# A change to a kernel

A Trainium2 kernel in raw Bass. Each change is traced through the code before it is run; then its result is given, and at the end why.

## The inputs

From the reference program:

~~~python
D_MODEL = 1024
BATCH = 1
SEQ = 512
DEPTH = 2
GRID_W = 64
CTX_LEN = 256
N_MIXERS = 2
N_GLA_LAYERS = (DEPTH + 1) // 2
N_MLA_LAYERS = DEPTH // 2
EPS = 1e-6
GLA_HEADS = 4
GLA_DK = D_MODEL // 2 // GLA_HEADS
GLA_DV = D_MODEL // GLA_HEADS
GLA_GATE_RANK = 16
GLA_GATE_NORMALIZER = 16.0
GLA_CHUNK = 64
GLA_IN = 2 * GLA_HEADS * GLA_DK + 2 * GLA_HEADS * GLA_DV
MLA_HEADS = 8
MLA_NOPE = 128
MLA_ROPE = 64
MLA_QK = MLA_NOPE + MLA_ROPE
MLA_V = 128
MLA_Q_RANK = 384
MLA_KV_RANK = 256
MLA_DOWN = MLA_Q_RANK + MLA_KV_RANK + MLA_ROPE
ROPE_THETA = 10000.0
ROPE_FREQS = MLA_ROPE // 4
Q_BLOCK = 128
D_FF = 2816
CONV_W = 3
HEAD_DIM = 64
SWA_Q_HEADS = 8
SWA_KV_HEADS = 2
WINDOW = 128
BLOCK = 128
DIFF_HEADS = 4
DIFF_QK_DIM = 64
DIFF_V_DIM = 2 * DIFF_QK_DIM
D_FF_2 = ((8 * D_MODEL // 3 + 127) // 128) * 128
CONV_WIDTH = 3
NEG = -1e30
SWA_Q = SWA_Q_HEADS * HEAD_DIM
SWA_KV = SWA_KV_HEADS * HEAD_DIM
DIFF_Q = DIFF_HEADS * 2 * DIFF_QK_DIM
DIFF_V = DIFF_HEADS * DIFF_V_DIM
def setup_inputs(seed=0):
    out = dict(first_inputs(seed))
    for name, value in second_inputs(seed + 1).items():
        if name != "x":
            out[name + "_2"] = value
    return out
def setup_inputs(seed=0):
    import zlib
    import numpy as np
    out = dict(_drawn_inputs(seed))
    spreads = {}
    factors = {'gla_gate_b': 4.126,
     'gla_out_norm': 4.358,
     'mla_q_lora_norm': 8.0,
     'mla_kv_lora_norm': 3.168,
     'mla_q_norm': 8.0,
     'mla_k_norm': 8.0,
     'ffn_conv_b': 3.029,
     'qn_a_2': 8.0,
     'kn_a_2': 8.0,
     'sink_2': 8.0,
     'qn_b_2': 5.516,
     'kn_b_2': 5.922,
     'lk2_2': 4.175,
     'subln_2': 3.916,
     'g_ffn_2': 3.25,
     'conv_b_2': 4.673}
    for name, (base, spread) in spreads.items():
        noise = np.random.default_rng([zlib.crc32(name.encode()), seed]).standard_normal(out[name].shape)
        drawn = base * np.exp(spread * noise) if base else spread * noise
        out[name] = __import__('jax').numpy.asarray(drawn.astype(out[name].dtype))
    for name, factor in factors.items():
        out[name] = (out[name] * factor).astype(out[name].dtype)
    return out
~~~

## The kernel

This version passes the check below. Parts that the changes do not touch are left out, as marked.

~~~python
from contextlib import ExitStack
import numpy as np
import concourse.bass as bass
from concourse import mybir
F32 = mybir.dt.float32
F32R = mybir.dt.float32r
I32 = mybir.dt.int32
ALU = mybir.AluOpType
ACT = mybir.ActivationFunctionType
AX = mybir.AxisListType
P = 128
D = 1024
DT = D // P
NX, NC_ = 512, 256
NT = NX + NC_
SEG_X, SEG_C = (0, NX), (NX, NT)
ALL, ONLY_X = (SEG_X, SEG_C), (SEG_X,)
# ... lines 18 to 24 left out
GH = 4
# ... lines 26 to 34 left out
FFN_T = (33, 135)
# ... lines 36 to 39 left out
C_ID, C_ONE, C_BLK, C_LAM, C_SEL, C_FIX = 0, 128, 256, 384, 390, 392
# ... lines 41 to 82 left out
        self.sems, self.n, self.passed = sems, {k: 0 for k in sems}, []
    def at(self, name, lag=0, on=None):
        v = self.n[name] - lag
        return (self.sems[on or name], v) if v > 0 else None
    def next(self, name, by=1):
        self.n[name] += by
        return self.at(name)
# ... lines 90 to 195 left out
def mla_specs(QN0, QR0, MK0, MV0):
    s = [dict(kind="norm", latent="q", k=3, dmas=2, segs=ONLY_X, half=True, dim=64, gain="qn_rope",
              dst=QR0 + j * NX, rope=QR0 + j * NX) for j in range(4)]
    s += [dict(kind="norm", latent="q", k=3, dmas=1, segs=ONLY_X, half=False, dim=P, gain="qn_nope",
               dst=QN0 + h * NX) for h in range(8)]
    s += [dict(kind="norm", latent="kv", k=2, dmas=1, segs=ALL, half=False, dim=P, gain="kn_nope",
               dst=MK0 + h * NT) for h in range(8)]
    s += [dict(kind="turn", latent="kv", k=2, dmas=1, segs=ALL, dst=MV0 + h * P, pitch=D) for h in range(8)]
    return s
def second_specs(QA0, KA0, VA0, QB0, KB0, VB0):
    def normed(dst, gain, dmas=1):
        return dict(kind="norm", k=8, dmas=dmas, segs=ONLY_X, half=True, dim=64, gain=gain, dst=dst, rope=dst)
    def turned(dst, pitch):
        return dict(kind="turn", k=8, dmas=1, segs=ONLY_X, dst=dst, pitch=pitch)
# ... lines 210 to 215 left out
def build(nc, A, out):
    ctx = ExitStack()
    with ctx:
# ... lines 219 to 228 left out
        T = sb("temps", [P, 6, NT])
        SQSUM = sb("square_sum", [P, NT])
        CF = sb("fixed_constants", [P, C_FIX])
# ... lines 232 to 235 left out
        ADA_IN = sb("modulation_weights", [P, 1024])
# ... lines 237 to 245 left out
        def v_(name, i=0, n=1):
            return VT[:, col[name] + i:col[name] + i + n]
# ... lines 248 to 263 left out
        PS = ctx.enter_context(nc.psum_tensor("psum", [P, 8, 512], F32))
        PSF = PS[:, :, :].rearrange("p b n -> p (b n)")
# ... lines 266 to 268 left out
        def pair(q):
            return PSF[:, q * 1024 + 128:q * 1024 + 128 + NT]
        def flat(q):
            return PSF[:, q * 1024:q * 1024 + NT]
        def pieces(segs):
# ... lines 274 to 277 left out
            return ((0, HALF), (HALF, HALF)) if segs is ALL else ((0, NX),)
        def width(segs):
            return NT if segs is ALL else NX
        def lin_at(t, segs, slots, upper=0):
            if segs is SHIFTED or segs is SHIFTED_X:
# ... lines 283 to 289 stand in the diff
        def raw(t):
            return RAW[:, PLACE[t]:PLACE[t] + ROWS[t] * P]
# ... lines 292 to 295 left out
        def f_(start, size):
            return AF[:, start:start + size]
        def r_(start, size):
            return AR[:, start:start + size]
# ... lines 300 to 332 left out
        names = """setup_dma x_in0 x_in1 x_in2 x_in3 x_in4 x_in5 x_in6 x_in7 pc_dma w_in0 w_in1 w_in2 w_in3 w_in4 w_in5 ada_in0 ada_in1 ada_in2 ada_in3 ada_in4 ada_in5 ada_in6 ada_in7 rows_in rows_silu block_in0 block_in1 block_in2 block_in3 late_in0 late_in1 out_dma w2_dma
# ... lines 334 to 340 stand in the diff
        sems = {n: ctx.enter_context(nc.semaphore(n)) for n in names}
        def conv_col(kind, l, tap, part, half, i):
            if kind == 1:
                return v_("conv_w", l * 132 + tap * 44 + part * FT + half * FH + i)
            return v_("conv_w2", l * 66 + tap * FT + half * FH + i)
        def bias_col(kind, l, part, half, i):
            if kind == 1:
                return v_("conv_b", l * 44 + part * FT + half * FH + i)
            return v_("conv_b2", l * 22 + half * FH + i)
# ... lines 350 to 364 left out
        def r_tile(h, v):
# ... lines 366 to 373 stand in the diff
            return AF[:, W0 + (h % 2 * 8 + 6) * NT:W0 + (h % 2 * 8 + 8) * NT].rearrange("p (a n) -> p a n", a=2)[:, :, NT // 2:NT]
        GATED = [T[:, 2, :], ADA_IN[:, 0:NT]]
        STATE = [T[:, 3, 0:512], SQSUM[:, 0:512]]
        LATENTS = ((3, NX, LC0, 384, CNQ0), (2, NT, LC0 + 3 * NX, 256, CN0), (1, NT, LC0 + 3 * NX + 2 * NT, 64, None))
        E1 = [T[:, 2 + n, :] for n in range(4)]
        KV_ROOT, KPE_ROOT, KPE_SQ = (f_(a, NT) for a in (6144, 9216, 8448))
# ... lines 380 to 388 left out
        MLA_ROPES, ROPES, ROPE_LAG = 5, 13, 4
# ... lines 390 to 406 left out
        def _(sp):
            C = Counts(sems)
            def load(t):
                if FREED[t] > 0:
                    sp.wait_ge(sems["lin_done"], FREED[t])
# ... lines 412 to 432 left out
            sp.dma_start(f_(C_ROWS[0], 2048), A["c_rows"]).then_inc(*C.out("rows_in", 16))
# ... lines 434 to 438 left out
            for t in range(4, N_TILES):
# ... lines 440 to 443 left out
                if t == FFN_T[0] + 3:
                    sp.dma_start(f_(C_ROWS[1], 2048), A["c_rows"]).then_inc(*C.out("rows_in", 16))
                if 0 <= t - FFN_T[0] - FFN_LEAD < FFN_BLOCKS:
                    load_block(MIX_BLOCKS + t - FFN_T[0] - FFN_LEAD)
                if t == GLA_OUT + 4:
                    sp.wait_ge(*C.next("o_done", GH))
# ... lines 450 to 454 left out
            for m in range(DT):
                sp.wait_ge(*C.next("free_v"))
# ... lines 457 to 459 left out
        def _(pool):
            C = Counts(sems)
            pool.dma_start(CF[:, :], const[:, 0:C_FIX]).then_inc(*C.out("setup_dma", 16))
            def swap_rows(to, dst, landed):
                for row in range(2):
                    pool.dma_start(to[row:P:2, :], AF[1 - row:P:2, dst:dst + NX]).then_inc(*C.out(landed, 16))
            def swap(dst, made, turned):
                pool.wait_ge(sems["tail_made"], made)
                if turned >= 2:
                    pool.wait_ge(sems["rope_made"], turned)
# ... lines 470 to 476 left out
            for l in range(2):
                turned = 4 + ROPES * l
# ... lines 479 to 483 left out
        def _(pe):
            C = Counts(sems)
            ident, ones, blk = CF[:, C_ID:C_ID + P], CF[:, C_ONE:C_ONE + P], CF[:, C_BLK:C_BLK + P]
            mm = pe.matmul
            def linear(n, segs, hi, lo, free, slots, ready=None, between=None, upper=0, inside=None):
                tiles = range(C.n["lin_done"], C.n["lin_done"] + n)
                for t in tiles:
                    if inside is None:
                        pe.wait_ge(sems["w_lo"], t + 1)
                    wait(pe, C.at(free, lag=slots - 1))
                    C.n[free] += 1
                n_k = ROWS[tiles[0]]
                for k in range(n_k):
# ... lines 497 to 499 left out
                    for t in tiles:
                        if inside is not None and k == 0:
                            pe.wait_ge(sems["w_lo"], t + 1)
                        for a, (w, x) in enumerate(((w_hi(t), hi), (w_hi(t), lo), (w_lo(t), hi))):
                            for s, m in pieces(segs):
                                last = mm(lin_at(t, segs, slots, upper)[:, s:s + m], w[:, c], x(k, s, m),
                                          start=(k == 0 and a == 0), stop=(k == n_k - 1 and a == 2))
                        if k == n_k - 1:
                            last.then_inc(*C.out("lin_done"))
                        if inside is not None:
                            inside(k, t)
                    if between is not None:
                        between(k)
            def progress(name, n):
                base = C.n[name]
# ... lines 515 to 521 stand in the diff
                pe.wait_ge(*C.next("res_sq", 8))
                for s, n in pieces(segs):
                    last = mm(dst[:, s:s + n], ones, T[:, 5, s:s + n], start=False, stop=True)
# ... lines 525 to 563 left out
            def turn_v(s, behind):
                pe.wait_ge(*C.at("free_a", lag=behind))
# ... lines 566 to 570 left out
            def decays(h):
                wait(pe, C.at("kt_made"))
                def part(d, a, n):
                    return mm(work(d)[:, a:a + n], AF[64 * d:64 * d + 32, W2_0 + h * P:W2_0 + (h + 1) * P],
                              AF[64 * d:64 * d + 32, Z1_0 + a:Z1_0 + a + n], start=True, stop=True)
                part(0, 512, 256).then_inc(*C.out("z_shared"))
                part(0, 0, 512).then_inc(*C.out("z_done"))
                part(1, 256, 512)
                pe.wait_ge(*C.at("z_shared"))
                part(1, 0, 256).then_inc(*C.out("z_done"))
            for m in range(2, 24):
                linear(1, ALL, hi, lo, "free_a", 2)
                if 9 <= m <= 16:
                    turn_v((m - 1) % 2, 1)
                if m == 18:
                    pe.wait_ge(*C.at("vt_done"))
                    pe.wait_ge(*C.next("w2_dma", 16))
                    decays(0)
# ... lines 589 to 594 stand in the diff
                        last = pe.transpose(work(d)[:, t * P:(t + 1) * P], gla_tile(h, 4 + d)[:, t * P:(t + 1) * P], ident)
                last.then_inc(*C.out("kt_done"))
            def turn_out(h, free):
                pe.wait_ge(*free)
# ... lines 599 to 605 stand in the diff
                C.n["o_taken"] += 2
                q, k, ks = lambda d: queries(h, d), lambda d: keys(h, d), lambda d: gla_tile(h, 6 + d)
                def at(d, t):
                    return PS[:, d, t * P:(t + 1) * P] if t < 4 else PS[:, 2, d * 256 + (t - 4) * P:d * 256 + (t - 3) * P]
                for n, group in enumerate((((0, t) for t in range(4)), ((1, t) for t in range(4)), ((d, t) for t in (4, 5) for d in range(2)))):
# ... lines 611 to 616 left out
                    for d, t in group:
                        late = t * P + 64 * (1 - d)
# ... lines 619 to 624 stand in the diff
                def added(j):
                    for d in range(2):
# ... lines 627 to 629 left out
                    last.then_inc(*C.out("state_done"))
                def carried(j):
                    for d in range(2):
                        t = GLA_ORDER[d][j]
                        pe.wait_ge(sems["upd"], first + 2 * (j - 1) + d + 1)
                        last = mm(PS[:, t // 2, t % 2 * 256:t % 2 * 256 + 256], queries(h, d)[:, t * P:(t + 1) * P],
                                  STATE[d][:, (j - 1) % 2 * 256:(j - 1) % 2 * 256 + 256], start=False,
# ... lines 637 to 645 stand in the diff
                for t in range(NTT):
                    mm(PS[:, t // 2, t % 2 * 256:t % 2 * 256 + 256], mixed(h)[:, t // 3, t % 3 * P:t % 3 * P + P], Vt[:, t, h * 256:(h + 1) * 256],
# ... lines 648 to 653 left out
                if h:
                    turn_out(h - 1, (sems["z_taken"], 2 * h + 4) if h + 1 < GH else C.at("kt_made"))
# ... lines 656 to 658 left out
                carried(5).then_inc(*C.out("o_done"))
                C.n["upd"] += 2 * (NTT - 1)
                if h + 1 < GH:
# ... lines 662 to 676 stand in the diff
                nt = width(segs)
                hi, lo = (raw_hi, raw_lo) if raw else (hi_of(nt), lo_of(nt))
                a_hi = lambda k, a, n: r_(ACT0 + k * nt + a, n)
                a_lo = lambda k, a, n: r_(ACT0 + FH * nt + k * nt + a, n)
                if raw:
                    linear(1, segs, hi, lo, "free_v", 4, progress("raw_done", 8), between=lambda k: norm_sum(segs) if k == 6 else None)
                else:
                    norm_sum(segs)
                    linear(2, segs, hi, lo, "free_v", 4, progress("h_done", 8))
# ... lines 686 to 690 left out
            class Tail:
                def __init__(self):
                    self.n = 0
                def stage2(self, spec, behind):
                    par = self.n % 2
                    self.n += 1
                    pe.wait_ge(*C.at("free_a", lag=behind))
                    wait(pe, C.at("tail_sum", lag=1, on="tail_made"))
                    dst = flat(2 + par)
                    if spec["kind"] == "norm":
                        if spec["segs"] is ALL:
                            dst = pair(2 + par)
                        for s, n in pieces(spec["segs"]):
                            last = mm(dst[:, s:s + n], blk if spec["half"] else ones, T[:, par, s:s + n], start=True, stop=True)
                    else:
                        for t in range(width(spec["segs"]) // P):
                            last = pe.transpose(dst[:, t * P:(t + 1) * P], T[:, par, t * P:(t + 1) * P], ident)
# ... lines 708 to 714 left out
                        tail.stage2(specs[n - 1], int(n < len(specs)))
            def wide_hi(k, a, n):
# ... lines 717 to 722 stand in the diff
                if m == 2:
                    pe.wait_ge(*C.next("kpe_squared"))
                    pe.wait_ge(sems["rs_made"], ROOTS_AHEAD + 1)
                else:
                    pe.wait_ge(*C.next("lat_sum"))
                segs = ONLY_X if m == 0 else ALL
                dst = PS[:, 4, :] if m == 0 else pair(2)
                src = KPE_SQ if m == 2 else SQSUM
                for s, n in pieces(segs):
                    last = mm(dst[:, s:s + n], blk if m == 2 else ones, src[:, s:s + n], start=True, stop=True)
# ... lines 733 to 740 left out
            def lin(n, s):
# ... lines 742 to 752 left out
                if n == 1:
                    pe.wait_ge(sems["rs_made"], ROOTS_AHEAD + 2)
# ... lines 755 to 811 left out
            MLA_NORMS = 20
            hi2, lo2 = hi_of(NX), lo_of(NX)
            VB = AF[:, VB0:VB0 + 4 * NX].rearrange("p (t v) -> p t v", v=NX)
            for l in range(2):
# ... lines 816 to 820 left out
                tails, turns, normed = C.n["tail_sum"], MLA_ROPES + ROPES * l, MLA_NORMS + 13 * l
                base, fed = C.n["nm_made"], C.n["y_done"]
                def taken_from(n):
                    if specs[n]["kind"] == "norm":
                        pe.wait_ge(sems["tail_rs"], normed + sum(s["kind"] == "norm" for s in specs[:n + 1]))
# ... lines 826 to 895 left out
                def between(n):
                    p = band_step(n)
                    def at(k):
                        if n == 0 and k == 3:
                            sums()
                        if p is not None:
                            if k == 0:
                                scores(p)
                            if k == 2:
                                turn(p - 1)
                            if k == 4:
                                values(p - 2)
                                scores(p + 1)
                        if n == 17 and k == 3:
                            wide_scores(0)
                        if n and k == (3 if p is None else 5):
                            tail(n - 1)
                        if n == 17 and k == 6:
                            wide_scores(1)
                        if p is not None:
                            if k == 6:
                                turn(p)
                            if k == 7:
                                values(p - 1)
# ... lines 920 to 982 left out
        def _(act):
            C = Counts(sems)
            eps = CF[:, C_LAM + 5:C_LAM + 6]
            def step(out_, in_, func, signal, after=None, **kw):
                wait(act, after or C.before_last())
                act.activation(out_, in_, func, **kw).then_inc(*C.out(signal))
            def load_set(which):
                act.add_instruction(mybir.InstLoadActFuncSet(name=nc.get_next_instruction_name(), act_func_set_id=which))
            def inverse_root(dst, src, dim, signal):
                step(dst, src, ACT.Ln, "act_own", scale=1.0 / dim, bias=eps)
                step(dst, dst, ACT.Exp, signal, after=C.at("act_own"), scale=-0.5)
# ... lines 994 to 998 left out
            def ahead():
                t = C.n["lin_done"]
                C.n["lin_done"] += 1
# ... lines 1002 to 1005 left out
            def norm(segs, shift, dim=D, splits=((2, 2),)):
# ... lines 1007 to 1013 stand in the diff
                for k in range(DT):
                    act.wait_ge(*C.next("t_made"))
                    for s in segs:
                        step(r_(k * nt + s[0], seg_n(s)), T[:, (0, 1, 3)[k % 3], s[0]:s[1]], ACT.Identity,
                             "h_hi" if s is segs[-1] else "act_own", bias=shift(k, s))
# ... lines 1019 to 1033 left out
            def residual(segs, squares, gain=None):
                nt, added = width(segs), C.n["sq_added"]
                for m in range(8):
                    rows_first = gain is not None and m == 7
                    if rows_first:
                        C.n["lin_done"] += 1
                    else:
                        ahead()
                    C.n["free_v"] += 1
                    if rows_first:
                        wait(act, C.at("free_v"))
                        raw_high(m, segs, gain)
                    if squares:
                        square(m, X[:, m, 0:nt], nt, added, C.at("free_v"))
                    if gain is not None and not rows_first:
                        raw_high(m, segs, gain)
                    if rows_first:
                        split_to(C.n["lin_done"] + 1)
                if squares:
                    C.n["sq_added"] += 6
# ... lines 1054 to 1058 left out
            def ffn_up(kind, l, half, segs):
                nt = width(segs)
                for i in range(FH):
                    raw = kind == 2
                    for part in range(2):
# ... lines 1064 to 1066 left out
                        if kind == 1 or part == 0:
                            if raw:
                                act.wait_ge(*C.next("raw_scaled"))
                            else:
                                act.wait_ge(*C.at("lin_done"))
                            step(T[:, part, 0:nt], SCALED[i % 2] if raw else lin_at(t, segs, 4), ACT.Identity, "u_made",
                                 scale=conv_col(kind, l, 1, part, half, i), bias=bias_col(kind, l, part, half, i))
                    act.wait_ge(*C.next("free_v", 2 if kind == 1 else 1))
                    step(T[:, 2, 0:nt], T[:, 1 if kind == 1 else 0, 0:nt], ACT.Silu, "silu_made")
                    if kind == 1 or raw:
                        act.wait_ge(*C.next("prod_made"))
                    if kind == 2:
                        act.wait_ge(*C.next("free_v"))
# ... lines 1080 to 1114 left out
            def key_exponential(h, d):
                act.wait_ge(*C.next("b_made"))
                step(key_gates(h, d), gate_sums(h, d), ACT.Exp, "exps_made", scale=-1.0 / 16)
            def query_exponential(h, d):
                step(queries(h, d), gate_sums(h, d), ACT.Exp, "exps_made", scale=1.0 / 16)
            def chunk_ends(h):
                for d, at in enumerate((63, 0)):
                    ends = gate_sums(h, d)[:, at:NT:CHUNK]
# ... lines 1123 to 1133 stand in the diff
            silu_rows(0)
            for m in range(25):
                t = ahead()
                act.wait_ge(*C.at("lin_done"))
                src = lin_at(t, ALL, 4 if m < 3 else 2)
                if m == 17:
                    act.wait_ge(sems["mod_made"], FIRST + MIX_BLOCKS)
                if m == 0:
                    step(f_(Z1_0, NT), src, ACT.Identity, "free_a", bias=v_("gate_one"))
# ... lines 1143 to 1163 left out
            def keys_turned(h):
                act.wait_ge(*C.next("kt_done"))
                for d in range(2):
                    step(gla_tile(h, 4 + d), work(d), ACT.Copy, "kt_made")
            def high(h):
                for v in range(2):
                    act.wait_ge(*C.next("gated"))
                    step(r_(y_tile(h, v), NT), GATED[v], ACT.Copy, "h_hi")
            def taken(h):
# ... lines 1173 to 1199 stand in the diff
            def pipeline(specs, slots, latents):
                for n in range(len(specs) + 1):
                    latents(n)
                    if n < len(specs):
                        par, sp_ = n % 2, specs[n]
                        t = ahead()
                        act.wait_ge(*C.at("lin_done"))
                        wait(act, C.at("tail_sum", on="tail_made"))
                        src, nt = lin_at(t, sp_["segs"], slots), width(sp_["segs"])
# ... lines 1209 to 1232 left out
            def latent_high(m):
                n_t, nt, _, _, dst = LATENTS[m]
# ... lines 1235 to 1270 left out
            def turned(n):
                act.wait_ge(*C.next("tp_done"))
                step(PT1[n % 4], flat(0), ACT.Copy, "pt_made")
# ... lines 1274 to 1288 left out
            for l in range(2):
# ... lines 1290 to 1316 left out
                def turned(n):
                    if not 0 <= n < 16:
                        return
                    w = window(n % 4)[1] * P
                    act.wait_ge(*C.next("tp_done"))
                    step(f_(PT2 + n % 2 * 1024, 2 * w).rearrange("p (h k) -> p h k", h=2), PS[:, 6:8, 0:w], ACT.Copy, "pt_made")
# ... lines 1323 to 1353 left out
                def turned(n):
                    act.wait_ge(*C.next("tp_done"))
                    step(PTB[:, :, n % 4 * P:(n % 4 + 1) * P], PS[:, 0, :].rearrange("p (t q) -> p t q", q=P),
                         ACT.Copy, "pt_made")
# ... lines 1358 to 1389 left out
        def _(dve):
            C = Counts(sems)
            def step(op, signal, *args, after=None, **kw):
                wait(dve, after or C.before_last())
                op(*args, **kw).then_inc(*C.out(signal))
            tt, stt, ts, cp = dve.tensor_tensor, dve.scalar_tensor_tensor, dve.tensor_scalar, dve.tensor_copy
# ... lines 1396 to 1405 left out
            def norm(segs, gain, shift):
                t, nt = C.n["lin_done"], width(segs)
                wait(dve, C.at("dve_own"))
                dve.wait_ge(*C.next("rs_made"))
# ... lines 1410 to 1414 left out
                for k in range(DT):
                    if k + 1 < DT:
                        scaled(k + 1)
                    dve.wait_ge(*C.next("h_hi"))
# ... lines 1419 to 1442 left out
            def modulation(b):
# ... lines 1444 to 1447 left out
                for s in (1, 0) if rows < 64 else (0,):
                    dst = ada_block(b) if s == 0 else scratch.rearrange("p a n -> p (a n)")[:, 0:1024]
                    step(dve.tensor_tensor_reduce, "dve_own" if s else "mod_made", dst, ada_block(b), f_(C_ROWS[late] + s * 1024, 1024),
                         1.0, v_("b_ada", rows), ALU.mult, ALU.add, MOD[:, 2 * rows + s:2 * rows + s + 1])
# ... lines 1452 to 1455 left out
            def residual(segs, gate, squares, upper=0, gain=None):
                nt = width(segs)
                for m in range(8):
                    late_modulation(C.n["lin_done"])
                    rows_first = gain is not None and m == 7
                    t = C.n["lin_done"]
                    if rows_first:
                        C.n["lin_done"] += 1
                    else:
                        ahead()
                    dve.wait_ge(*C.at("lin_done"))
                    for s in segs:
                        x = X[:, m, s[0]:s[1]]
                        step(stt, "free_v" if s is segs[-1] else "dve_own", x, lin_at(t, segs, 4, upper)[:, s[0]:s[1]], gate(m, s), x,
                             ALU.mult, ALU.add)
                    if rows_first:
                        raw_low(6, gain, segs)
                        raw_low(7, gain, segs)
                    if squares and m >= 2:
                        add_square(m - 1, nt)
                    if rows_first:
                        split_to(t + 2)
                    elif gain is not None and m:
                        raw_low(m - 1, gain, segs)
                if squares:
                    C.n["res_sq"] += 1
# ... lines 1482 to 1493 left out
            def ffn_up(kind, l, half, segs):
                nt = width(segs)
                for i in range(FH):
                    raw = kind == 2
                    for part in range(2):
# ... lines 1499 to 1501 left out
                        if raw and part == 0:
                            dve.wait_ge(*C.at("lin_done"))
                            src = SCALED[i % 2]
                            step(tt, "raw_scaled", halves(src), halves(lin_at(t, segs, 4)), RS, ALU.mult)
                        if kind == 1 or part == 0:
                            dve.wait_ge(*C.next("u_made"))
                            conv(kind, l, half, i, part, segs, src)
                        else:
                            dve.wait_ge(*C.at("lin_done"))
                    dve.wait_ge(*C.next("silu_made"))
# ... lines 1512 to 1517 left out
                    dve.wait_ge(*C.next("act_hi"))
                    step(tt, "act_ready", r_(ACT0 + FH * nt + i * nt, nt), T[:, 3, 0:nt], r_(ACT0 + i * nt, nt).bitcast(F32),
                         ALU.subtract)
            def ffn(kind, l, segs, gain, shift, gate, last=False, next_gain=None):
                if kind == 1:
                    norm(segs, gain, shift)
                else:
                    dve.wait_ge(*C.next("rs_made"))
# ... lines 1526 to 1563 left out
            def mod_col(l, tile):
                def g(m, s):
                    a = 2 * m + (l * 96 + 2 * tile + (0 if s is SEG_X else 1))
                    return MOD[:, a:a + 1]
                return g
# ... lines 1569 to 1573 left out
            def first_low(k):
                dve.wait_ge(*C.next("h_hi"))
# ... lines 1576 to 1582 left out
            dve.wait_ge(*C.next("rs_made"))
# ... lines 1584 to 1609 left out
            def decayed_keys(h):
                k = f_(QK0 + (4 + h) * NT, NT)
# ... lines 1612 to 1618 stand in the diff
                    step(tt, "dve_own", far[:, d, d::2], far[:, d, d::2], chunk[:, d, 1 - d::2], ALU.mult)
# ... lines 1620 to 1625 stand in the diff
                step(stt, "lk_made", by_chunk(gla_tile(h, 6 + d)[:, 0:NT // 2]), by_parity(keys(h, d), d), 2.0 ** -LIFT,
                     decay(h, 1)[:, d, d::2].rearrange("p (c o) -> p c o", o=1).broadcast_to([P, NTT, CHUNK]), ALU.mult, ALU.mult)
            def decayed_queries(h, d):
                step(stt, "qk_made", queries(h, d), f_(QK0 + h * NT, NT), float(P) ** -0.5, queries(h, d), ALU.mult, ALU.mult)
# ... lines 1630 to 1635 left out
            for t in range(24):
# ... lines 1637 to 1646 left out
                    dve.wait_ge(*C.next("pc_dma", 16))
                if t in (21, 22):
# ... lines 1649 to 1661 stand in the diff
                    step(dve.copy_predicated, "dve_own", T[:, d, 512:768].rearrange("p (t q) -> p t q", q=P),
                         tri[:, d].broadcast_to([P, 2, P]), PS[:, 2, d * 256:(d + 1) * 256].rearrange("p (t q) -> p t q", q=P))
                halves = [T[:, d, :].rearrange("p (a n) -> p a n", a=2) for d in range(2)]
                step(tt, "mt_made", mixed(h), *halves, ALU.add, after=C.at("dve_own"))
                for d in range(2):
                    late = by_parity(queries(h, d), 1 - d)
                    step(tt, "q2_made", late, late,
                         decay(h, 0)[:, d, d::2].rearrange("p (c o) -> p c o", o=1).broadcast_to([P, NTT, CHUNK]), ALU.mult)
            def update(h, j):
                dve.wait_ge(*C.next("state_done"))
                for d in range(2):
# ... lines 1673 to 1675 left out
                    if j == 0:
                        step(cp, "upd", new, brought)
# ... lines 1678 to 1690 stand in the diff
                decayed_queries(0, d)
            dve.wait_ge(sems["lin_done"], 25)
# ... lines 1693 to 1695 left out
            ahead()
# ... lines 1697 to 1703 stand in the diff
                    log_gates(h + 1)
                update(h, 2)
                if ahead_of:
                    running_sum(h + 1, 0)
# ... lines 1708 to 1723 stand in the diff
                dve.wait_ge(*C.next("kpe_in" if key else f"rot_in{r}", 32))
                step(tt, "dve_own", SQSUM[:, 0:NX], KPE_TURNED if key else ROTATED[r], CP[:, PC_SIN:PC_SIN + NX], ALU.mult)
                step(tt, "dve_own", f_(dst, NX), f_(dst, NX), CP[:, PC_COS:PC_COS + NX], ALU.mult)
                step(tt, "rope_made", f_(dst, NX), f_(dst, NX), SQSUM[:, 0:NX], ALU.add, after=C.at("dve_own"))
# ... lines 1728 to 1746 left out
            dve.wait_ge(*C.next("rs_made"))
            def taken(m):
                t = C.n["lin_done"] - 1
                src = lin_at(t, SHIFTED_X if m < 3 else SHIFTED, 2)
                dve.wait_ge(*C.at("lin_done"))
# ... lines 1752 to 1762 left out
            def latent(m):
                n_t, nt, base, _, dst = LATENTS[m]
                dve.wait_ge(*C.next("rs_made"))
                for t in range(n_t):
                    buf = T[:, 3 if t % 2 == 0 else 5, 0:nt]
                    step(stt, "t_made", buf, f_(base + t * nt, nt), v_("q_lora", t), T[:, 4, 0:nt], ALU.mult, ALU.mult)
                    dve.wait_ge(*C.next("h_hi"))
                    a = dst + t * nt
                    step(tt, "cn_done", r_(a + 1536, nt), buf, r_(a, nt).bitcast(F32), ALU.subtract)
            def latents(n):
                _, nt, base, _, dst = LATENTS[1]
                if n == 0:
                    dve.wait_ge(*C.next("rs_made"))
                    for t in range(2):
                        step(stt, "t_made", KV_BUFS[t], thirds(f_(base + t * nt, nt)), v_("kv_lora", t), thirds(KV_ROOT), ALU.mult, ALU.mult)
                if n == 1:
                    dve.wait_ge(*C.next("rs_made"))
                    step(stt, "kpe_made", f_(KPE0, nt), f_(LATENTS[2][2], nt), v_("kn_rope"), KPE_ROOT, ALU.mult, ALU.mult)
                if n == 2:
                    for t in range(2):
                        dve.wait_ge(*C.next("h_hi"))
# ... lines 1784 to 1810 left out
            def low(h):
                dve.wait_ge(*C.next("y_hi"))
                step(tt, "y_done", r_(8 * NX + h * NX, NX), PS[:, 2 + h % 2, :], r_(h * NX, NX).bitcast(F32), ALU.subtract)
# ... lines 1814 to 1831 left out
            for l in range(2):
# ... lines 1833 to 1835 left out
                dve.wait_ge(*C.next("rs_made"))
# ... lines 1837 to 1864 left out
                def low(j):
                    dve.wait_ge(*C.next("y_hi"))
                    step(tt, "y_done", r_(j * NX + 8 * NX, NX), PS[:, 2, :], r_(j * NX, NX).bitcast(F32), ALU.subtract)
                tails, normed = C.n["tail_sum"], C.n["tail_rs"]
                def scaled(n):
                    dve.wait_ge(sems["lin_done"], t0 + n + 1)
# ... lines 1871 to 1930 left out
                def low(j):
                    dve.wait_ge(*C.next("y_hi"))
                    step(tt, "y_done", r_(j * NX + 12 * NX, NX), T[:, 3, 0:NX], r_(j * NX + 4 * NX, NX).bitcast(F32), ALU.subtract)
                for n in range(16):
# ... lines 1935 to 1940 left out
                    else:
                        dve.wait_ge(*C.at("lin_done"))
# ... lines 1943 to 1971 left out
~~~

## The check

Each version is built for the chip and then run in the instruction-level simulator with its race detector on. The run must end, and the outputs must be finite and agree with the reference within bounds. A version can fail by a data race, a semaphore race, a deadlock, NaN or inf, wrong values, a read of memory that it has not written, or a refusal by the build. The simulator fills memory that was never written with NaN and refuses most reads of bytes that still belong to an earlier tile.

## Change 1, to the kernel above

~~~diff
--- before.py
+++ after.py
@@ -283,7 +283,7 @@
                 a = t % slots * 1024 + (128 if segs is SHIFTED else 256)
                 return PSF[:, a:a + segs[0][1]]
             if segs is ALL:
-                return pair((t + upper) % slots)
+                return pair((t + upper + (2 if FFN_T[0] <= t < FFN_T[0] + 60 else 0)) % slots)
             if slots == 4:
                 return PS[:, upper + t % 4, :]
             return PS[:, (upper + 2 * (t - upper)) % 4, :] if upper else PS[:, 2 * (t % 2), :]
@@ -334,7 +334,7 @@
             vt_in ready act_own dve_own w_hi w_lo lin_done free_a free_v
             tr_done cs_made ada_done ada_turned rows_made mod_made res_sq sq_added sum_done rs_made t_made h_hi h_done
             vt_done z_shared z_done z_taken l_made b_made exps_made ends_made ks_made lk_made qk_made q2_made kt_done kt_made sc_done mt_made
-            state_done upd o_done o_taken sq_made on_made ot_done gated u_made silu_made prod_made act_hi act_ready
+            state_done upd o_done o_taken sq_made on_made ot_done ot_taken gated u_made silu_made prod_made act_hi act_ready
             tail_sum tail_rs tail_made rot_in0 rot_in1 kpe_in rope_made down_taken shift_hi lat_sq lat_sum kpe_squared cn_done kpe_made
             nm_made e_made p_made tp_done pt_made pv_done y_hi y_done od_made
             lam_in lam_sum lam_exp sub_rs zero_made raw_hi raw_done raw_scaled dve_gate""".split()
@@ -366,8 +366,12 @@
             return R0 + (2 * h + v) * NT
         def y_tile(h, v):
             return QK0 + (h + 4 * v) * NT
+        def ffn_sum(t):
+            return pair((t + (2 if t == FFN_T[0] else 0)) % 4)
         def work(d):
             return PSF[:, 2560 + d * NT:2560 + (d + 1) * NT]
+        def turned(h, v):
+            return PSF[:, v * NT:(v + 1) * NT] if h == GH - 1 else work(v)
         def normed_piece(t):
             return T[:, 4 + t // 3, t % 3 * 256:t % 3 * 256 + 256]
         def mixed(h):
@@ -515,7 +519,7 @@
                 C.n[name] += n
                 return lambda k: (sems[name], base + k + 1)
             def norm_sum(segs, at=None):
-                dst = at if at is not None else pair(C.n["lin_done"] % 4) if segs is ALL else PS[:, 4, :]
+                dst = at if at is not None else ffn_sum(C.n["lin_done"]) if segs is ALL else PS[:, 4, :]
                 pe.wait_ge(*C.next("sq_added", 6))
                 for s, n in pieces(segs):
                     mm(dst[:, s:s + n], ones, SQSUM[:, s:s + n], start=True, stop=False)
@@ -589,6 +593,8 @@
             pe.wait_ge(*C.at("free_a"))
             Vt = AF[:, V0:V0 + 6 * D].rearrange("p (t v) -> p t v", v=D)
             def turn_keys(h):
+                if h >= 2:
+                    pe.wait_ge(*C.next("ot_taken", 2))
                 for d in range(2):
                     pe.wait_ge(*C.next("ks_made"))
                     for t in range(NTT):
@@ -599,7 +605,7 @@
                 pe.wait_ge(*C.next("on_made", NTT))
                 for v in range(2):
                     for t in range(NTT):
-                        last = pe.transpose(work(v)[:, t * P:(t + 1) * P], normed_piece(t)[:, v * P:(v + 1) * P], ident)
+                        last = pe.transpose(turned(h, v)[:, t * P:(t + 1) * P], normed_piece(t)[:, v * P:(v + 1) * P], ident)
                 last.then_inc(*C.out("ot_done"))
             def gla_scores(h):
                 wait(pe, C.at("o_taken"))
@@ -619,6 +625,10 @@
                         last = mm(at(d, t)[64 * d:64 * d + 64, 64 * (1 - d):64 * (2 - d)], ks(d)[:, t * 64:(t + 1) * 64],
                                   q(d)[:, late:late + 64], start=True, stop=True)
                     last.then_inc(*C.out("sc_done"))
+                    if n == 1:
+                        pe.wait_ge(*C.next("kt_made", 2))
+                        if h + 1 < GH:
+                            decays(h + 1)
             turn_keys(0)
             for h in range(GH):
                 first = C.n["upd"]
@@ -637,9 +647,6 @@
                                   stop=(GLA_ORDER[1 - d].index(t) <= j), skip_group_check=True)
                     return last
                 gla_scores(h)
-                pe.wait_ge(*C.next("kt_made", 2))
-                if h + 1 < GH:
-                    decays(h + 1)
                 added(0)
                 added(1)
                 pe.wait_ge(*C.next("mt_made"))
@@ -662,15 +669,15 @@
                     turn_keys(h + 1)
             def last_head(k):
                 if k == 3:
-                    turn_out(GH - 1, C.next("gated", 2 * (GH - 1)))
+                    turn_out(GH - 1, C.at("o_taken"))
             yr = progress("h_done", 8)
             def residual(segs, hi, lo, ready=None, first=1, upper=0, between=None, inside=None):
                 linear(first, segs, hi, lo, "free_v", 4, ready, between, upper, inside)
                 for _ in range(first, 8):
                     linear(1, segs, hi, lo, "free_v", 4, upper=upper)
-            pe.wait_ge(*C.at("o_taken"))
+            pe.wait_ge(*C.next("ot_taken", 2))
             residual(ALL, lambda k, a, n: r_(y_tile(k // 2, k % 2) + a, n), lambda k, a, n: r_(r_tile(k // 2, k % 2) + a, n),
-                     yr, 2, 3, between=last_head)
+                     yr, 2, 1, between=last_head)
             raw_hi = lambda k, a, n: r_(RAW0 + k * NX + a, n)
             raw_lo = lambda k, a, n: r_(RAW0 + 8 * NX + k * NX + a, n)
             def ffn(segs, raw=False):
@@ -717,6 +724,7 @@
                 return down_row(k, 0)[:, a:a + n]
             def wide_lo(k, a, n):
                 return down_row(k, 1)[:, a:a + n]
+            pe.wait_ge(*C.at("free_v", lag=1))
             linear(1, SHIFTED_X, wide_hi, wide_lo, "down_taken", 2, progress("raw_done", 8),
                    between=lambda k: norm_sum(ALL, pair(2)) if k == 6 else None)
             def latent_sum(m):
@@ -1007,7 +1015,7 @@
                 t, nt = C.n["lin_done"], width(segs)
                 load_set(LN_EXP_SET)
                 act.wait_ge(*C.next("sum_done"))
-                inverse_root(T[:, 2, 0:nt], pair(t % 4) if segs is ALL else PS[:, 4, :], dim, "rs_made")
+                inverse_root(T[:, 2, 0:nt], ffn_sum(t) if segs is ALL else PS[:, 4, :], dim, "rs_made")
                 for after, n in splits:
                     if after < 0:
                         split_to(t + n)
@@ -1123,11 +1131,6 @@
                     step(decay(h, 0)[:, d], ends, ACT.Exp, "ends_made", scale=1.0 / 16)
                     for kind in (1, 2):
                         step(decay(h, kind)[:, d], ends, ACT.Exp, "ends_made", scale=1.0 / 16, bias=v_("lift"))
-            def exponentials(h):
-                for d in range(2):
-                    key_exponential(h, d)
-                    query_exponential(h, d)
-                chunk_ends(h)
             def silu_rows(n):
                 act.wait_ge(*C.next("rows_in", 16))
                 step(f_(C_ROWS[n], 2048), f_(C_ROWS[n], 2048), ACT.Silu, "rows_silu")
@@ -1173,27 +1176,47 @@
                 act.wait_ge(*C.next("o_done"))
                 for n in range(2):
                     step(T[:, 4 + n, :], PSF[:, n * NT:(n + 1) * NT], ACT.Copy, "o_taken")
-            def normed(h):
+            def squared_out():
                 for t in range(NTT):
                     scrap = (SQSUM, T[:, 3])[t % 2][:, 512:768]
                     step(scrap, normed_piece(t), ACT.Square, "sq_made", after=C.at("o_taken") if t == 0 else None,
                          accum_out=ST[:, t:t + 1])
+            def normed():
                 step(ST[:, 8:8 + NTT], ST[:, 0:NTT], ACT.Ln, "act_own", after=C.at("sq_made"), scale=1.0 / 256, bias=eps)
                 step(ST[:, 8:8 + NTT], ST[:, 8:8 + NTT], ACT.Exp, "act_own", after=C.at("act_own"), scale=-0.5)
                 for t in range(NTT):
                     step(normed_piece(t), normed_piece(t), ACT.Identity, "on_made", after=C.at("act_own") if t == 0 else None,
                          scale=ST[:, 8 + t:9 + t])
+            def turned_out(h, v):
+                if v == 0:
+                    act.wait_ge(*C.next("ot_done"))
+                    act.wait_ge(sems["h_done"], DT + 2 * h)
+                step(GATED[v], work(v), ACT.Identity, "ot_taken", scale=v_("gla_norm", v))
             keys_turned(0)
             for h in range(GH):
                 if h + 1 < GH:
                     softplus(h + 1)
-                    exponentials(h + 1)
                 if h:
-                    high(h - 1)
+                    normed()
+                if h + 1 < GH:
+                    key_exponential(h + 1, 0)
+                    query_exponential(h + 1, 0)
+                if h:
+                    turned_out(h - 1, 0)
+                if h + 1 < GH:
+                    key_exponential(h + 1, 1)
+                    chunk_ends(h + 1)
+                if h:
+                    turned_out(h - 1, 1)
+                if h + 1 < GH:
+                    query_exponential(h + 1, 1)
                 taken(h)
                 if h + 1 < GH:
                     keys_turned(h + 1)
-                normed(h)
+                if h:
+                    high(h - 1)
+                squared_out()
+            normed()
             high(GH - 1)
             residual(ALL, True)
             ffn(1, 0, ALL, mod_shift(0, 1), gain=down_gain)
@@ -1612,7 +1635,7 @@
                 chunk, far = decay(h, 0), decay(h, 2)
                 dve.wait_ge(*C.next("exps_made"))
                 step(tt, "dve_own", keys(h, 0), k, key_gates(h, 0), ALU.mult)
-                dve.wait_ge(*C.next("exps_made", 3 if h else 1))
+                dve.wait_ge(*C.next("exps_made", 2 if h else 1))
                 step(tt, "dve_own", keys(h, 1), k, key_gates(h, 1), ALU.mult)
                 dve.wait_ge(*C.next("ends_made", 6))
                 for d in range(2):
@@ -1620,6 +1643,8 @@
                 step(tt, "dve_own", tile_decay(h), chunk[:, :, 0::2], chunk[:, :, 1::2], ALU.mult)
             def scaled_keys(h):
                 for d in range(2):
+                    if h and d:
+                        dve.wait_ge(*C.next("exps_made"))
                     step(stt, "ks_made", by_chunk(gla_tile(h, 4 + d)), by_chunk(keys(h, d)), 2.0 ** -LIFT,
                          decay(h, 2)[:, d].rearrange("p (c o) -> p c o", o=1).broadcast_to([P, NCH, CHUNK]), ALU.mult, ALU.mult)
             def lifted_keys(h, d):
@@ -1649,13 +1674,15 @@
                     running_sum(0, t - 21)
                 if t == 23:
                     step(dve.memset, "dve_own", T[:, 0:2, :], 0.0)
-            def masked(h):
+            def masked(h, fill):
                 tri = CP[:, PC_FWD:PC_FWD + 2 * P].bitcast(I32).rearrange("p (d o q) -> p d o q", d=2, o=1)
                 for d in range(2):
                     dve.wait_ge(*C.next("sc_done"))
                     dve.sem_inc(sems["dve_gate"], 1)
                     step(dve.copy_predicated, "dve_own", T[:, d, 0:512].rearrange("p (t q) -> p t q", q=P),
                          tri[:, d].broadcast_to([P, 4, P]), PS[:, d, :].rearrange("p (t q) -> p t q", q=P))
+                    if fill:
+                        low(h - 2, d)
                 dve.wait_ge(*C.next("sc_done"))
                 dve.sem_inc(sems["dve_gate"], 1)
                 for d in range(2):
@@ -1678,13 +1705,18 @@
                     else:
                         step(stt, "upd", new, old, tile_decay(h)[:, d, t:t + 1], brought, ALU.mult, ALU.add)
             def gated(h):
-                dve.wait_ge(*C.next("ot_done"))
+                if h + 1 < GH:
+                    dve.wait_ge(*C.next("ot_taken", 2))
+                else:
+                    dve.wait_ge(*C.next("ot_done", GH))
                 for v in range(2):
-                    step(stt, "gated", GATED[v], work(v), v_("gla_norm", v), f_(r_tile(h, v), NT), ALU.mult, ALU.mult)
-            def low(h):
-                for v in range(2):
-                    dve.wait_ge(*C.next("h_hi"))
-                    step(tt, "h_done", r_(r_tile(h, v), NT), GATED[v], r_(y_tile(h, v), NT).bitcast(F32), ALU.subtract)
+                    if h + 1 < GH:
+                        step(tt, "gated", GATED[v], GATED[v], f_(r_tile(h, v), NT), ALU.mult)
+                    else:
+                        step(stt, "gated", GATED[v], turned(h, v), v_("gla_norm", v), f_(r_tile(h, v), NT), ALU.mult, ALU.mult)
+            def low(h, v):
+                dve.wait_ge(*C.next("h_hi"))
+                step(tt, "h_done", r_(r_tile(h, v), NT), GATED[v], r_(y_tile(h, v), NT).bitcast(F32), ALU.subtract)
             decayed_keys(0)
             dve.wait_ge(*C.next("exps_made", 2))
             for d in range(2):
@@ -1697,7 +1729,9 @@
             gains(0, 1)
             for h in range(GH):
                 ahead_of = h + 1 < GH
-                masked(h)
+                if h >= 2:
+                    gated(h - 2)
+                masked(h, h >= 2)
                 update(h, 0)
                 update(h, 1)
                 if ahead_of:
@@ -1708,16 +1742,17 @@
                 update(h, 3)
                 if ahead_of:
                     running_sum(h + 1, 1)
-                if h:
-                    gated(h - 1)
                 update(h, 4)
                 if ahead_of:
                     decayed(h + 1)
-                if h:
-                    low(h - 1)
+                else:
+                    gated(h - 1)
+                    for v in range(2):
+                        low(h - 1, v)
             gated(GH - 1)
-            low(GH - 1)
-            residual(ALL, mod_col(0, 16), True, 3)
+            for v in range(2):
+                low(GH - 1, v)
+            residual(ALL, mod_col(0, 16), True, 1)
             ffn(1, 0, ALL, mod_gain(0, 1), mod_col(0, 24), mod_col(0, 40), next_gain=down_gain)
             def rotate(dst, key=False):
                 r = (C.n["rope_made"] - 1) % 2
~~~

### Trace

1. Hunks in order.
   - `lin_at` shifts ALL tiles 33..92 by two pairs.
   - Semaphore `ot_taken` is new.
   - `ffn_sum` and `turned` are new PSUM views.
   - `norm_sum` uses `ffn_sum`.
   - `turn_keys` waits `ot_taken` for h>=2.
   - `turn_out` writes `turned(h, v)`.
   - `decays(h + 1)` moves into score group 1.
   - The last `turn_out` waits `o_taken`, and the output projection waits `ot_taken` with upper 1.
   - A `free_v` lag-1 wait precedes tile 93.
   - ACT `norm` reads `ffn_sum`.
   - `exponentials` goes. `normed` is split, `turned_out` evacuates PSUM into `GATED`, and the head loop is reordered.
   - The DVE `exps_made` waits are split 1, 2, 1.
   - `gated(h-2)` and `low(h-2, d)` move to the next head, with a tail for heads 2 and 3.

2. PSUM map. `work(0)` is columns 2560..3327 (banks 5, 6) and `work(1)` is 3328..4095 (banks 6, 7). `turned(3, v)` is 0..1535, banks 0 to 2, the same bytes `taken` reads. pair(2) is banks 4, 5 and pair(3) is banks 6, 7.

3. Output projection. The loop `for m in range(25)` puts its first tile at 25. With upper 1, tiles 25..32 take pairs 2,3,0,1,2,3,0,1. Tiles 25 and 26 touch banks 4..7. Who last read those? `turned_out(2, v)` did; PE's `ot_taken` waits are 2 (`turn_keys(2)`), 4 (`turn_keys(3)`), 6 (before the residual), matching three heads of two. `keys_turned(3)` is covered by `kt_made` 8 in scores(3). `update(3, 3)` is covered by `carried(5)`, which waits for `upd` up to first+10. Nothing is left open there.

4. Dropping the `o_taken` wait before tile 25: ACT then reads banks 0..2 while PE writes 4..7, which are disjoint. `turn_out(3)`, which does write banks 0..2, waits `C.at("o_taken")`.

5. Does tile 27 in pair(0) overwrite `turned(3, v)` under `gated(3)`? `free_v` gives it no wait. But `linear(2, ...)` finishes k=7 for tiles 25 and 26 first, and progress there requires `h_done` 16. That is `low(3, 1)`, later than both `gated(3)` reads on DVE. PE issues tile 27 after that wait.

6. FFN transition. Tile 33 maps to (33+2)%4=3, 34 to 0, 35 to 1, 36 to 2. The residual ended on pair 1, so the sequence skips pair 2. Lag 3 at tile 33 gives `free_v` 5, yet pair 3 last held tile 30, which is the sixth. So `free_v` alone does not protect it. `norm_sum` first waits for six more `sq_added`; the sixth is `add_square(6)` in m=7, issued after tile 32's `free_v` step. Tile 30 is long read. Tile 33 itself needs `h_done`, which follows `rs_made`, so the sum in pair 3 is consumed and every residual slot is free. `ffn_sum(33)` is pair 3 on PE and on ACT; `ffn_sum(0)` stays pair 0.

7. Extent: two halves of 22 up tiles and 8 down tiles give 60, tiles 33..92. All printed readers go through `lin_at` with the absolute t, so the shift is uniform.

8. After it, tile 92 is pair 2, tile 91 pair 1, tile 90 pair 0. Tile 93 starts at 1024+256, banks 2 and 3, which is tile 91's pair. `C.at("free_v", lag=1)` covers exactly tile 91. `norm_sum(ALL, pair(2))` comes after `sq_added`, after tile 92's read. Tile 94 uses pair 0, and tile 90 was freed before 91.

9. `GATED` lifetime. `turned_out(h, 0)` waits `h_done` 8+2h: 8, 10, 12. Those are "norm done", `low(0, 1)`, `low(1, 1)`. `low` itself waits `h_hi`, so `high` of the old head has read too. `gated(h)` waits `ot_taken` 2, 4, 6. `gated(3)` follows `low(2, ·)` on DVE, and `before_last` separates its writes from them.

10. First use of `T[:, 2]` and ADA_IN as `GATED` by ACT: turned_out(0, ·) follows `key_exponential(2, ·)`, whose `b_made` waits order it behind DVE's earlier modulation. Overlap with `running_sum(h+1, 1)` on `T[:, 2]` is possible in time; that body is left out.

11. Deadlock, head 1. ACT: softplus(2), normed, exponentials with the two halves of turned_out(0) among them, taken(1), keys_turned(2), high(0). high(0) waits `gated(0)`, first thing in DVE's head 2. DVE reaches it after `decayed(2)`, whose four exponentials and six ends precede taken(1) on ACT. PE's turn_out(0) needs only `on_made`, earlier on ACT than the new `ot_done` wait, and `z_taken`, which DVE's `log_gates(2)` signals after ACT's softplus(2).

12. Head 2: turned_out(1, 0) waits `h_done` 10, from `low(0, 1)` inside masked(2). That needs the second `sc_done`, which PE signals before its `kt_made` wait, and high(0), already issued. The third score group waits for `kt_made`, from keys_turned(2), ahead of high(0). Head 3 has the same shape: `h_done` 12, `gated(1)` then `low(1, ·)`. DVE's late `low(2, ·)` needs high(2), after taken(3); of DVE, `o_done` needs only work issued before it. turn_out(3) is at k=3, needing `h_done` 12, before the k=6 wait on head 3. No cycle appears.

13. `exps_made` for h>=1: key0, query0, key1, query1. DVE waits 1, then 3 (key1), then 4 before `scaled_keys` d=1. Is `decayed_queries(h, 1)` behind the fourth? The body of `decayed` is left out, so its order is not shown. `scaled_keys` writes `gla_tile(h, 5)` only after the fourth. Totals stay 4 per head, and the head-0 values 1, 1, 2 are unchanged.

14. T4/T5: squared_out(h) reads after `o_taken`. normed() starts from `C.at("sq_made")`. taken(h) overwrites after `ot_done`, waited in turned_out(h-1, 0). softplus now sits between squares and roots; ST columns keep their values in the printed code. `accum_out` order is kept.

15. Counts: `ot_done` is 4 in total, and DVE's `C.next("ot_done", GH)` is its first use, giving 4. `gated` is 8, consumed one by one by `high`. PE drops its own `gated` wait of 6; the work area is no longer its target, so nothing needed it. Moving `decays` keeps its writes in banks 5..7, away from scores in 0..2, and behind `kt_made`.

16. Operands: the Identity activation with a [P,1] scale from PSUM to SBUF is legal, and `tensor_tensor` on two SBUF inputs starting at partition 0 is legal. `masked` calls `low` by name before the later `low(h)` definitions rebind it. A later local `turned` in the PE or DVE body would matter; none is printed.

17. Weighing: the riskiest new access is the last head's transpose in banks 0..2 beside the projection. It is closed by the upper-1 placement and by `h_done` 16 before tile 27. Second is pair 1 under tile 93, closed by the lag-1 wait. The residual risk is in unseen bodies (`running_sum`, `decayed`). The forecast is that the version passes.

Verdict before the run: it passes the check (chance of passing: 80 in 100).

### Result

The version passed the check. It also gave the right result on a Trainium2 chip.

## Why change 1 passed

A near version failed with a data race:

~~~text
PsumBankConflict: PSUM bank conflict (core 0): PE WRITE(psum) and the earlier DVE READ(psum) both use PSUM bank 2, partitions 0-31, and nothing orders them: the earlier instruction is DVE instruction #888 and engine PE is only synchronized with DVE instructions through #887.
[cut]
~~~

From that version to this one:

~~~diff
--- before.py
+++ after.py
@@ -725,4 +725,5 @@
             def wide_lo(k, a, n):
                 return down_row(k, 1)[:, a:a + n]
+            pe.wait_ge(*C.at("free_v", lag=1))
             linear(1, SHIFTED_X, wide_hi, wide_lo, "down_taken", 2, progress("raw_done", 8),
                    between=lambda k: norm_sum(ALL, pair(2)) if k == 6 else None)
~~~

The tightest place is tile 93, the first after the shifted range. `lin_at` now adds 2 for tiles 33 to 92, so tile 91 lies in pair (91+2)%4 = 1, columns 1152 to 1919, banks 2 and 3. Tile 93 uses `t % slots * 1024 + 256` with two slots: column 1280 onward, banks 2 and 3 again. Its `down_taken` counter says nothing about tile 91. The added `pe.wait_ge(*C.at("free_v", lag=1))` leaves out only tile 92, so it waits for tile 91's last residual read.

Without that line, the near run reported a PE write and a DVE read in bank 2, with PE synchronized only through #887 while the read is #888. The message names no tile. Likely #888 is the `SEG_X` `stt` of tile 91, the only tile-91 residual read reaching bank 2 (`SEG_C` starts at column 1664, bank 3).

Before the change tile 91 sat in pair 3, banks 6 and 7, and banks 2 and 3 last held tile 89, two tiles older. Likely the `w_lo` wait of tile 93 already covered that one; the DVE code that signals it is left out. The `raw_done` wait at k = 0 asks only for the first `raw_low`, which DVE issues before tile 89's read. The deciding rule, that two engines must be ordered per PSUM bank and quadrant, is on the Trainium skill's PSUM page and agrees with the message.

The trace in hindsight. Step 8 decided it: it placed tiles 91 and 93 in the same banks and named the lag-1 wait as cover for tile 91. A recount of columns and `free_v` values agrees. Step 7 rests on the half width, whose value is not printed. Step 10 left `running_sum` open and step 13 left the body of `decayed` open; both are left out. The pass settles those two doubts for the checker, and the right result on the chip supports it there. Step 17 ranked this place second, yet it is where the near version failed; the passing version does not have that fault.

To carry over. When a change renumbers the PSUM slots of a range of tiles, recompute at the range's end which older tile shares banks with the first tile outside it, and find a wait that covers that tile's last read, especially where the free counter changes as well.
